# A change to a kernel

A Trainium2 kernel in raw Bass. Each change is traced through the code before it is run; then its result is given, and at the end why.

## The inputs

From the reference program:

~~~python
D_MODEL = 1024
BATCH = 1
SEQ = 2048
DEPTH = 1
GRID_W = 64
CTX_LEN = 256
D_MIX = D_MODEL
D_CONF = D_MIX // 4
D_SC = D_MIX // 4
GLA_HEADS = 4
GLA_DK = D_MIX // 4 // GLA_HEADS
GLA_DV = D_MIX // 2 // GLA_HEADS
GLA_RANK = 16
GLA_TAU = 16.0
GLA_CHUNK = 32
CONF_K = 31
SC_K = 3
N_EXPERTS = 16
EC_FACTOR = 2
D_EXPERT = D_MODEL
EPS = 1e-6
CONF_IN = 2 * D_CONF
GLA_QK = GLA_HEADS * GLA_DK
GLA_V = GLA_HEADS * GLA_DV
SC_IN = 3 * D_SC
OFF_Q = CONF_IN
OFF_K = OFF_Q + GLA_QK
OFF_V = OFF_K + GLA_QK
OFF_AF = OFF_V + GLA_V
OFF_AB = OFF_AF + GLA_RANK
OFF_R = OFF_AB + GLA_RANK
OFF_SC = OFF_R + GLA_V
D_IN = OFF_SC + SC_IN
SPLITS = [OFF_Q, OFF_K, OFF_V, OFF_AF, OFF_AB, OFF_R, OFF_SC]
kernel_name = 'hybrid_conformer_gla_shortconv_ec_moe_dit'
_drawn_inputs = setup_inputs
def setup_inputs(seed: int = 0) -> dict:
    key = jax.random.key(seed)
    ks = jax.random.split(key, 32)
    f32 = jnp.float32
    nrm = lambda k, shape, scale: jax.random.normal(k, shape, f32) * scale
    L = DEPTH
    return {
        'x': nrm(ks[0], (BATCH, SEQ, D_MODEL), 1.0),
        'c': nrm(ks[1], (BATCH, D_MODEL), 1.0),
        'ctx': nrm(ks[2], (BATCH, CTX_LEN, D_MODEL), 1.0),
        'c_ctx': nrm(ks[3], (D_MODEL,), 1.0),
        'ada_w': nrm(ks[4], (L, D_MODEL, 6 * D_MODEL), 0.5 * D_MODEL ** -0.5),
        'ada_b': nrm(ks[5], (L, 6 * D_MODEL), 0.02),
        'norm1_w': 1.0 + nrm(ks[6], (L, D_MODEL), 0.02),
        'norm2_w': 1.0 + nrm(ks[7], (L, D_MODEL), 0.02),
        'w_in': nrm(ks[8], (L, D_MODEL, D_IN), D_MODEL ** -0.5),
        'conf_dw_w': nrm(ks[9], (L, CONF_K, D_CONF), CONF_K ** -0.5),
        'conf_dw_b': nrm(ks[10], (L, D_CONF), 0.02),
        'conf_ln_w': 1.0 + nrm(ks[11], (L, D_CONF), 0.02),
        'conf_ln_b': nrm(ks[12], (L, D_CONF), 0.02),
        'gla_wa_f': nrm(ks[13], (L, GLA_RANK, GLA_QK), GLA_RANK ** -0.5),
        'gla_ba_f': nrm(ks[14], (L, GLA_QK), 0.02),
        'gla_wa_b': nrm(ks[15], (L, GLA_RANK, GLA_QK), GLA_RANK ** -0.5),
        'gla_ba_b': nrm(ks[16], (L, GLA_QK), 0.02),
        'gla_gn_w': 1.0 + nrm(ks[17], (L, GLA_V), 0.02),
        'sc_w': nrm(ks[18], (L, SC_K, D_SC), SC_K ** -0.5),
        'sc_b': nrm(ks[19], (L, D_SC), 0.02),
        'w_out': nrm(ks[20], (L, D_MIX, D_MODEL), D_MIX ** -0.5),
        'router_w': nrm(ks[21], (L, D_MODEL, N_EXPERTS), D_MODEL ** -0.5),
        'exp_w1': nrm(ks[22], (L, N_EXPERTS, D_MODEL, D_EXPERT), D_MODEL ** -0.5),
        'exp_w3': nrm(ks[23], (L, N_EXPERTS, D_MODEL, D_EXPERT), D_MODEL ** -0.5),
        'exp_w2': nrm(ks[24], (L, N_EXPERTS, D_EXPERT, D_MODEL), D_EXPERT ** -0.5),
        'final_norm_w': 1.0 + nrm(ks[25], (D_MODEL,), 0.02),
    }
def setup_inputs(seed=0):
    import zlib
    import numpy as np
    out = dict(_drawn_inputs(seed))
    spreads = {}
    factors = {'ctx': 6.679,
     'c_ctx': 8.0,
     'norm1_w': 6.098,
     'norm2_w': 23.129,
     'conf_dw_b': 64.0,
     'conf_ln_w': 200.0,
     'conf_ln_b': 200.0,
     'gla_wa_f': 3.759,
     'gla_ba_f': 64.0,
     'gla_wa_b': 2.969,
     'gla_ba_b': 64.0,
     'gla_gn_w': 64.0,
     'sc_b': 64.0,
     'final_norm_w': 22.204}
    for name, (base, spread) in spreads.items():
        noise = np.random.default_rng([zlib.crc32(name.encode()), seed]).standard_normal(out[name].shape)
        drawn = base * np.exp(spread * noise) if base else spread * noise
        out[name] = __import__('jax').numpy.asarray(drawn.astype(out[name].dtype))
    for name, factor in factors.items():
        out[name] = (out[name] * factor).astype(out[name].dtype)
    return out
~~~

## The kernel

This version passes the check below. Parts that the changes do not touch are left out, as marked.

~~~python
import math
from contextlib import ExitStack
import concourse.bass as bass
from concourse import mybir
F32 = mybir.dt.float32
F32R = mybir.dt.float32r
BF16 = mybir.dt.bfloat16
I32 = mybir.dt.int32
U32 = mybir.dt.uint32
ALU = mybir.AluOpType
ACT = mybir.ActivationFunctionType
AX = mybir.AxisListType
P = 128
D = 1024
KD = D // P
L = 2048
LC = 256
LT = L + LC
NT = L // P
# ... lines 20 to 23 left out
DCONF = 256
HEADS = 4
DK = 64
DV = 128
# ... lines 28 to 33 left out
NE = 16
CAP = 256
# ... lines 36 to 45 left out
def alloc(nc, stack):
    def sb(name, shape, dt=F32):
        return stack.enter_context(nc.sbuf_tensor(name, shape, dt))
    def ps(name, shape, dt=F32):
        return stack.enter_context(nc.psum_tensor(name, shape, dt))
# ... lines 51 to 53 left out
    def link(ins):
        n[0] += 1
        ins.then_inc(sem, 1)
        eng.wait_ge(sem, n[0])
# ... lines 58 to 61 left out
    for _ in range(4):
# ... lines 63 to 66 left out
def phase_input(nc, v, sem):
    with ExitStack() as st:
        sb, ps = alloc(nc, st)
# ... lines 70 to 110 left out
        with nc.Block() as block:
            @block.sync
            def _(sp):
                for dst, src in loads:
                    sp.dma_start(dst, src).then_inc(s_vec, 16)
                for i in range(18):
                    if i >= 6:
                        g = next(n for n, m in enumerate(groups) if i - 6 in m)
                        sp.wait_ge(s_tp, 8 * (g + 1))
                    sp.dma_start(xb[i % 6][:, :], xsrc(i)).then_inc(s_x[i % 6], 16)
            @block.gpsimd
            def _(pool):
                pool.memset(v.ident[:, :], 0.0).then_inc(s_id, 1)
                pool.memset(v.ones[:, :], 1.0).then_inc(s_id, 1)
                pool.memset(v.epsc[:, :], EPS).then_inc(s_id, 1)
                pool.wait_ge(s_id, 3)
                pool.affine_select(out=v.ident[:, :], in_=v.ident[:, :], compare_op=ALU.not_equal, fill=1.0,
                                   base=0, pattern=[[-1, P]], channel_multiplier=1).then_inc(s_id, 1)
                def store(b):
                    if b < FIRST:
                        return
                    pool.wait_ge(s_mev, b + 1)
                    pool.dma_start(v.mods[:, b * 256:(b + 1) * 256], mrow[b % 8][:, :]).then_inc(s_mst, 16)
                for b in range(NBLK):
                    if b >= 3:
                        store(b - 3)
                    if b >= 3:
                        pool.wait_ge(s_mm, b - 2)
                    pool.dma_start(adaw[b % 3][:, :, :],
                                   v.ada_w[0, :, b * 256:(b + 1) * 256].rearrange("(k p) n -> p k n", p=P)
                                   ).then_inc(s_ada[b % 3], 16)
                for b in range(NBLK - 3, NBLK):
                    store(b)
                pool.wait_ge(s_mst, 16 * (NBLK - FIRST))
            @block.tensor
            def _(pe):
                pe.wait_ge(s_vec, 16 * len(loads))
                pe.wait_ge(s_id, 4)
                nc.tensor.transpose(tpb[0][:, 0:NVR], vrow[0:NVR, :], v.ident[0:NVR, 0:NVR]).then_inc(s_vt, 1)
# ... lines 150 to 181 left out
            def _(act):
                act.wait_ge(s_cols, 1)
                nc.scalar.activation(st1[:, :], v.vcol[:, R_C:R_C + 16], ACT.Exp, scale=-1.0).then_inc(s_sexp, 1)
                def squares(g):
                    for i in groups[g]:
# ... lines 187 to 189 left out
                        nc.scalar.activation(junk[:, :], xb[i % 6][:, :], ACT.Square,
                                             accum_out=ssq[:, i:i + 1]).then_inc(s_sq, 1)
# ... lines 192 to 202 left out
                for g in range(len(groups)):
# ... lines 204 to 208 left out
                    for k in range(KD):
# ... lines 210 to 212 left out
                        nc.scalar.activation(hf[n % 4][:, 0:2 * P], tpb[n % 4][:, 0:2 * P], ACT.Identity,
                                             bias=v.shift1[:, s, k:k + 1], scale=v.scale1[:, s, k:k + 1]
# ... lines 215 to 217 left out
            def _(dve):
# ... lines 219 to 248 left out
                nc.vector.scalar_tensor_tensor(v.scale1[:, :, :], modt[:, :, 8:16], 1.0,
                                               v.vcol[:, R_N1:R_N1 + 8].unsqueeze(1).to_broadcast([P, 2, 8]),
                                               ALU.add, ALU.mult).then_inc(s_mod, 1)
# ... lines 252 to 266 left out
def phase_project(nc, v, sem):
# ... lines 268 to 273 left out
    with ExitStack() as st:
        sb, ps = alloc(nc, st)
# ... lines 276 to 294 left out
        last, sent = [None] * 4, [0] * 4
# ... lines 296 to 306 left out
        with nc.Block() as block:
            @block.sync
            def _(sp):
                for i, (col, kind) in enumerate(tiles):
                    m = width(i)
                    if i >= 2:
                        sp.wait_ge(s_lo, i - 1)
                    sp.dma_start(wraw[i % 2][:, :, 0:m],
                                 v.w_in[0, :, col:col + m].rearrange("(k p) n -> p k n", p=P)
                                 ).then_inc(s_w[i % 2], 16)
            @block.gpsimd
            def _(pool):
                for i, (col, kind) in enumerate(tiles):
                    if kind in "ga":
                        continue
                    for n in range(blocks(i)):
                        _, tok, w = area(n)
                        pool.wait_ge(s_ev, before(i) + n + 1)
                        pool.dma_start(v.uT[col:col + width(i), tok:tok + w], stage[slot_of[i, n]][0:width(i), 0:w]
                                       ).then_inc(s_st[slot_of[i, n]], 16)
                for ch in range(2):
                    pool.wait_ge(s_cv, len(taps))
                    pool.dma_start(v.accT[ch * P:(ch + 1) * P, :], acc[:, ch, :]).then_inc(s_acc, 16)
                pool.wait_ge(s_acc, 32)
                for slot in range(4):
                    pool.wait_ge(s_st[slot], 16 * sent[slot])
# ... lines 333 to 361 left out
            def _(dve):
                done = 0
                for i, (col, kind) in enumerate(tiles):
# ... lines 365 to 375 left out
                    if i >= first_conv + 1:
                        share = -(-len(taps) // (n_tiles - first_conv - 2))
                        for t, ch in taps[done:done + share]:
# ... lines 379 to 382 left out
                            if s == 0:
                                nc.vector.tensor_scalar(acc[:, ch, :], zbuf[:, ch, :], wcol,
                                                        v.vcol[:, R_DWB + ch:R_DWB + ch + 1],
                                                        ALU.mult, ALU.add).then_inc(s_cv, 1)
                            else:
                                dve.wait_ge(s_cv, done - 1)
                                lo, hi = max(0, -s), min(GRID_W, GRID_W - s)
                                nc.vector.scalar_tensor_tensor(a3[:, :, lo:hi], z3[:, :, lo + s:hi + s], wcol,
                                                               a3[:, :, lo:hi], ALU.mult, ALU.add).then_inc(s_cv, 1)
# ... lines 392 to 422 left out
def phase_gla(nc, v, sem):
# ... lines 424 to 431 left out
    with ExitStack() as st:
        sb, ps = alloc(nc, st)
        qd, kd = sb("qd", [P, L]), sb("kd", [P, LT])
        vt = [sb(f"vt{i}", [P, LT]) for i in range(2)]
        k1, q1, kc, q4 = ([sb(f"{n}{i}", [P, L]) for i in range(2)] for n in ("k1", "q1", "kc", "q4"))
# ... lines 437 to 460 left out
        S = {n: sem("c_" + n) for n in (
            "wz", "c0", "c1", "const", "wab", "af0", "af1", "z", "ab", "mn", "l", "ln", "sub", "scn", "mg", "d1", "d2",
            "te", "t", "eg", "e1", "e2", "e3", "e4", "k3", "q1", "k1", "q4", "u", "ue", "fw", "bw", "s", "p",
            "o", "oe", "ost0", "ost1", "al", "k", "q", "v0", "v1")}
# ... lines 465 to 469 left out
        with nc.Block() as block:
            @block.gpsimd
            def _(pool):
# ... lines 473 to 482 left out
                pool.affine_select(out=dg[:, :], in_=dg[:, :], compare_op=ALU.not_equal, fill=2.0,
                                   base=0, pattern=[[-1, P]], channel_multiplier=1).then_inc(S["c1"], 1)
                pool.affine_select(out=m_up[:, :], in_=m_up[:, :], compare_op=ALU.is_ge, fill=0.0,
                                   base=0, pattern=[[-1, P]], channel_multiplier=1).then_inc(S["c1"], 1)
                pool.affine_select(out=m_low[:, :], in_=m_low[:, :], compare_op=ALU.is_gt, fill=0.0,
                                   base=0, pattern=[[1, P]], channel_multiplier=-1).then_inc(S["c1"], 1)
# ... lines 489 to 503 left out
            def _(sp):
                def loads(h):
                    wait(sp, "k1", h)
# ... lines 507 to 540 left out
            def _(pe):
# ... lines 542 to 612 left out
                for h in range(HEADS + 2):
# ... lines 614 to 622 left out
                    if y:
# ... lines 624 to 627 left out
                        pe.wait_ge(S["k1"], g + 1)
# ... lines 629 to 633 left out
            def _(act):
# ... lines 635 to 669 left out
                for h in range(HEADS + 2):
                    x, y, g, b = h < HEADS, 0 < h <= HEADS, h - 1, h % 2
                    for n, (o, w) in enumerate(PIECES):
                        if x:
                            act.wait_ge(S["z"], h * NPC + (n + 1))
                            wait(act, "d2", h)
                            nc.scalar.activation(tmp[:, o:o + w], zb[n % 2][:, 0:w], ACT.Abs,
                                                 bias=v.vcol[:, R_BA + h:R_BA + h + 1]).then_inc(S["ab"], 1)
                        if y:
                            turned(g, n)
                    if x:
                        act.wait_ge(S["ab"], NPC * (h + 1))
                        nc.scalar.activation(tmp[:, :], tmp[:, :], ACT.Exp, scale=-1.0).then_inc(S["l"], 1)
                        act.wait_ge(S["l"], h + 1)
                        nc.scalar.activation(tmp[:, :], tmp[:, :], ACT.Ln, bias=1.0).then_inc(S["ln"], 1)
# ... lines 685 to 695 left out
                    if x:
                        act.wait_ge(S["d2"], h + 1)
                        nc.scalar.activation(k3[b][:, :], k3[b][:, :], ACT.Exp, scale=-1.0 / TAU).then_inc(S["e3"], 1)
                        nc.scalar.activation(eg[b][:, :], mg[:, 1, :], ACT.Exp, scale=1.0 / TAU).then_inc(S["eg"], 1)
# ... lines 700 to 703 left out
                        nc.scalar.activation(k1[b][:, :], k1[b][:, :], ACT.Exp, scale=-1.0 / TAU).then_inc(S["e2"], 1)
# ... lines 705 to 707 left out
            def _(dve):
                def decays(h):
# ... lines 710 to 712 left out
                    for n, (o, w) in enumerate(PIECES):
                        dve.wait_ge(S["ab"], h * NPC + (n + 1))
                        nc.vector.tensor_scalar(a[:, o:o + w], zb[n % 2][:, 0:w], v.vcol[:, R_BA + h:R_BA + h + 1],
                                                0.0, ALU.add, ALU.min).then_inc(S["mn"], 1)
# ... lines 717 to 721 left out
                    nc.vector.tensor_tensor_scan(tmp[DK:P, ::-1], begin[DK:P, :], a[DK:P, ::-1], 0.0,
                                                 ALU.mult, ALU.add).then_inc(S["scn"], 1)
# ... lines 724 to 769 left out
                def finish(h):
# ... lines 771 to 776 left out
                    nc.vector.tensor_tensor(k1[b][:, :], k1[b][:, :], kd[:, LC:], ALU.mult).then_inc(S["k1"], 1)
# ... lines 778 to 792 left out
def phase_mix(nc, v, sem):
# ... lines 794 to 796 left out
    with ExitStack() as st:
        sb, ps = alloc(nc, st)
# ... lines 799 to 803 left out
        bank = [[ps(f"bm{j}{i}", [P, 512]) for i in range(NBK)] for j in range(2)]
        S = {n: sem("m_" + n) for n in ("z", "sc", "w0", "w1", "whi", "wlo", "mean", "xm", "sq", "used", "ms", "ln",
                                        "rs", "scale", "cat", "silu", "gated", "mid", "dl", "short")}
# ... lines 807 to 815 left out
        with nc.Block() as block:
            @block.sync
            def _(sp):
                def gates_in(h):
                    sp.wait_ge(S["cat"], NBK * (h - 1))
                    sp.dma_start(sr[h % 2][:, :], v.uT[OFF_R + h * DV:OFF_R + (h + 1) * DV, LC:]
                                 ).then_inc(s_r[h], 16)
                def w_in(*which):
                    for i in which:
                        k, half = pieces[i]
                        if i >= 2:
                            sp.wait_ge(S["wlo"], i - 1)
                        sp.dma_start(wr[i % 2][:, :], v.w_out[0, k * P:(k + 1) * P, half * HALF:(half + 1) * HALF]
                                     ).then_inc(S[f"w{i % 2}"], 16)
                for ch in range(2):
                    sp.dma_start(v.cat[:, ch, :], v.accT[ch * P:(ch + 1) * P, :]).then_inc(S["z"], 16)
                sp.dma_start(v.cat[:, 2, :], v.oT[0:DV, :]).then_inc(s_o[0], 16)
                w_in(*range(8))
                sp.wait_ge(S["short"], 1)
                for j in (1, 2, 0):
                    r = OFF_SC + j * DCONF + P
                    sp.dma_start(scu[:, j, :], v.uT[r:r + P, LC:]).then_inc(S["sc"], 16)
                w_in(8, 9)
                gates_in(2)
                w_in(*range(10, 14))
                gates_in(3)
                w_in(14, 15)
            @block.gpsimd
            def _(pool):
                def gated(ch):
                    pool.wait_ge(S["sc"], 48 * (ch + 1))
                    pool.tensor_tensor(scu[:, 2, :], scu[:, 2, :], scu[:, 1, :], ALU.mult).then_inc(S["gated"], 1)
                def out(ch):
                    pool.wait_ge(S["mid"], ch + 1)
                    y = v.cat[:, 6 + ch, :]
                    pool.tensor_tensor(y, y, scu[:, 0, :], ALU.mult).then_inc(S["short"], 1)
                for ch in range(2):
                    gated(ch)
                    out(ch)
                pool.wait_ge(S["short"], 2)
            @block.tensor
            def _(pe):
                pe.wait_ge(S["z"], 32)
                for n in range(NBK):
                    for ch in range(2):
                        last = nc.tensor.matmul(bank[1][n][:, :], v.ones[:, :], v.cat[:, ch, cols(n)],
                                                start=(ch == 0), stop=(ch == 1))
                    last.then_inc(S["mean"], 1)
                for i, (g, n, ch) in enumerate(squares):
                    pe.wait_ge(S["sq"], i + 1)
                    if g == 1:
                        pe.wait_ge(S["xm"], n + 1)
                    if g >= 2:
                        pe.wait_ge(S["ln"], (g - 2) * NBK + n + 1)
                    last = nc.tensor.matmul(bank[g % 2][n][:, :], v.ones[:, :], sq[i % 2][:, :],
                                            start=(g > 0 or ch == 0), stop=(g > 0 or ch == 1))
                    last.then_inc(S["used"], 1)
            @block.scalar
            def _(act):
# ... lines 875 to 889 left out
                def root(g):
                    for n in range(NBK):
                        act.wait_ge(S["used"], of_group[g][(n + 1) * len(of_group[g]) // NBK - 1] + 1)
                        if g:
                            act.wait_ge(S["scale"], NBK * (g - 1) + n + 1)
                        nc.scalar.activation(rs[n][:, :], bank[g % 2][n][:, :], ACT.Ln, bias=v.epsc[:, :],
                                             scale=1.0 / (DV if g else DCONF)).then_inc(S["ln"], 1)
                    for n in range(NBK):
                        act.wait_ge(S["ln"], NBK * g + n + 1)
                        nc.scalar.activation(rs[n][:, :], rs[n][:, :], ACT.Exp, scale=-0.5).then_inc(S["rs"], 1)
                for j in (1, 2, 0):
                    r = OFF_SC + j * DCONF
                    act.dma_start(scu[:, j, :], v.uT[r:r + P, LC:]).then_inc(S["sc"], 16)
# ... lines 903 to 916 left out
                for ch in range(2):
                    nc.scalar.activation(v.cat[:, ch, :], v.cat[:, ch, :], ACT.Silu,
                                         bias=v.vcol[:, R_LNB + ch:R_LNB + ch + 1],
                                         scale=v.vcol[:, R_LNW + ch:R_LNW + ch + 1]).then_inc(S["silu"], 1)
                act.wait_ge(S["silu"], 2)
            @block.vector
            def _(dve):
                link = linker(dve, S["dl"])
# ... lines 925 to 930 left out
                def short(ch):
# ... lines 932 to 935 left out
                    link(nc.vector.tensor_scalar(y, xh, w(1), v.vcol[:, R_SCB + ch:R_SCB + ch + 1], ALU.mult, ALU.add))
                    link(nc.vector.scalar_tensor_tensor(y[:, 1:], xh[:, :L - 1], w(0), y[:, 1:], ALU.mult, ALU.add))
                    nc.vector.scalar_tensor_tensor(y[:, :L - 1], xh[:, 1:], w(2), y[:, :L - 1],
                                                   ALU.mult, ALU.add).then_inc(S["mid"], 1)
                for n in range(NBK):
                    dve.wait_ge(S["mean"], n + 1)
                    z = v.cat[:, 0:2, cols(n)]
                    mean = bank[1][n][:, :].unsqueeze(1).to_broadcast([P, 2, NB])
                    nc.vector.scalar_tensor_tensor(z, mean, -1.0 / DCONF, z, ALU.mult, ALU.add).then_inc(S["xm"], 1)
                for g in range(GROUPS):
                    for i in w_of_group[g][:2]:
                        w_low(i)
                    for n in range(NBK):
                        dve.wait_ge(S["rs"], NBK * g + n + 1)
                        if g == 0:
                            z = v.cat[:, 0:2, cols(n)]
                            nc.vector.tensor_tensor(z, z, rs[n][:, :].unsqueeze(1).to_broadcast([P, 2, NB]),
                                                    ALU.mult).then_inc(S["scale"], 1)
                        else:
                            nc.vector.scalar_tensor_tensor(
                                v.cat[:, 1 + g, cols(n)], v.cat[:, 1 + g, cols(n)], v.vcol[:, R_GN + g - 1:R_GN + g],
                                rs[n][:, :], ALU.mult, ALU.mult).then_inc(S["scale"], 1)
                    if g:
                        dve.wait_ge(s_r[g - 1], 16)
                        for n in range(NBK):
                            dve.wait_ge(S["scale"], NBK * g + n + 1)
# ... lines 962 to 968 left out
def phase_out(nc, v, sem):
    with ExitStack() as st:
        sb, ps = alloc(nc, st)
# ... lines 972 to 980 left out
        rw = sb("rw", [P, KD, NE])
        ssq, msq, rst, nt = (sb("o_" + n, [P, NT]) for n in ("ssq", "msq", "rst", "nt"))
        nmax, esum, erec = (sb("o_" + n, [P, NT]) for n in ("nmax", "esum", "erec"))
        by = [ps(f"by{i}", [P, D]) for i in range(2)]
        bt = [ps(f"bt{i}", [P, 512]) for i in range(2)]
        bl = [ps(f"bl{i}", [P, 512]) for i in range(2)]
        S = {n: sem("d_" + n) for n in (
            "m", "ab", "n2", "rw", "x0", "x1", "chi", "clo", "y", "yr",
            "x2", "sq", "h2", "x2s0", "x2s1", "h2s0", "h2s1", "t", "te", "lg", "nm", "ex", "dl")}
        with nc.Block() as block:
# ... lines 991 to 996 left out
            def _(sp):
                for t in range(NT):
                    if t >= 2:
                        sp.wait_ge(S[f"x2s{t % 2}"], 16 * (t // 2))
                    sp.dma_start(xt[t % 2][:, :], v.x[0, t * P:(t + 1) * P, :]).then_inc(S[f"x{t % 2}"], 16)
                    if t >= 1:
                        store(sp, t - 1)
                store(sp, NT - 1)
                for i in range(2):
                    sp.wait_ge(S[f"x2s{i}"], 8 * NT)
                    sp.wait_ge(S[f"h2s{i}"], 8 * NT)
            @block.gpsimd
            def _(pool):
                pool.dma_start(mb[:, :, :], v.mods[0, 2 * D:5 * D].rearrange("(j n) -> j n", n=D)
                               .partition_broadcast(P)).then_inc(S["m"], 16)
                pool.dma_start(ab[:, :, :], v.ada_b[0, 2 * D:5 * D].rearrange("(j n) -> j n", n=D)
                               .partition_broadcast(P)).then_inc(S["ab"], 16)
                pool.dma_start(n2[:, :], v.norm2_w[0].partition_broadcast(P)).then_inc(S["n2"], 16)
                pool.dma_start(rw[:, :, :], v.router_w[0].rearrange("(k p) e -> p k e", p=P)).then_inc(S["rw"], 16)
            @block.tensor
            def _(pe):
                def turn(t):
                    pe.wait_ge(S["h2"], t + 1)
                    for b in range(2):
                        if t >= 1:
                            pe.wait_ge(S["te"], 2 * (t - 1) + b + 1)
                        for j in range(4):
                            k = 4 * b + j
                            last = nc.tensor.transpose(bt[b][:, j * P:(j + 1) * P], h2[t % 2][:, k * P:(k + 1) * P],
                                                       v.ident[:, :])
                        last.then_inc(S["t"], 1)
                def route(t):
# ... lines 1029 to 1033 left out
                    for k in range(KD):
                        last = nc.tensor.matmul(bl[t % 2][:, 0:NE], h2t[:, k, :], rw[:, k, :],
# ... lines 1036 to 1056 left out
            def _(act):
# ... lines 1058 to 1062 left out
                def norm(t):
                    act.wait_ge(S["x2"], t + 1)
                    nc.scalar.activation(h2[t % 2][:, :], xt[t % 2][:, :], ACT.Square,
                                         accum_out=ssq[:, t:t + 1]).then_inc(S["sq"], 1)
# ... lines 1067 to 1072 left out
                def expo(t):
                    act.wait_ge(S["nm"], t + 1)
                    nc.scalar.activation(v.aff[:, t, :], bl[t % 2][:, 0:NE], ACT.Exp, bias=nmax[:, t:t + 1],
                                         accum_out=esum[:, t:t + 1]).then_inc(S["ex"], 1)
# ... lines 1077 to 1092 left out
            def _(dve):
                link = linker(dve, S["dl"])
# ... lines 1095 to 1102 left out
                link(nc.vector.tensor_tensor(mb[:, :, :], mb[:, :, :], ab[:, :, :], ALU.add))
                dve.wait_ge(S["n2"], 16)
                link(nc.vector.scalar_tensor_tensor(mb[:, 2, :], mb[:, 2, :], 1.0, n2[:, :], ALU.add, ALU.mult))
                def soft_max(t):
                    dve.wait_ge(S["lg"], t + 1)
                    nc.vector.tensor_reduce(nmax[:, t:t + 1], bl[t % 2][:, 0:NE], AX.X, ALU.max, negate=True
                                            ).then_inc(S["nm"], 1)
                def normalise(t):
                    dve.wait_ge(S["ex"], t + 1)
                    link(nc.vector.reciprocal(erec[:, t:t + 1], esum[:, t:t + 1]))
                    link(nc.vector.tensor_scalar(v.aff[:, t, :], v.aff[:, t, :], erec[:, t:t + 1], None, ALU.mult))
                for t in range(NT):
# ... lines 1115 to 1121 left out
                    nc.vector.tensor_tensor(xt[t % 2][:, :], xt[t % 2][:, :], yt[:, :], ALU.add).then_inc(S["x2"], 1)
                    dve.wait_ge(S["sq"], t + 1)
                    link(nc.vector.tensor_scalar(msq[:, c], ssq[:, c], 1.0 / D, EPS, ALU.mult, ALU.add))
                    rsqrt(nc, link, rst[:, c], msq[:, c], nt[:, c])
                    link(nc.vector.scalar_tensor_tensor(h2[t % 2][:, :], xt[t % 2][:, :], rst[:, c], mb[:, 2, :],
                                                        ALU.mult, ALU.mult))
                    nc.vector.tensor_tensor(h2[t % 2][:, :], h2[t % 2][:, :], mb[:, 1, :], ALU.add).then_inc(S["h2"], 1)
                    if t >= 2:
                        soft_max(t - 2)
                    if t >= 3:
                        normalise(t - 3)
                soft_max(NT - 2)
                normalise(NT - 3)
                soft_max(NT - 1)
                normalise(NT - 2)
                normalise(NT - 1)
# ... lines 1138 to 1151 stand in the diff
        part, tile0 = sb("part", [P, 1]), sb("tile0", [P, NT])
        hot = [sb(f"hot{i}", [P, NT, CAP], BF16) for i in range(2)]
        lst = sb("lst", [P, NE, 2, 5])
# ... lines 1155 to 1163 stand in the diff
            return ap.unsqueeze(1).to_broadcast(wide)
        with nc.Block() as block:
            @block.sync
            def _(sp):
                for i in range(4):
                    o = 5 * D + i * 256
                    sp.dma_start(adaw[i][:, :, :], v.ada_w[0, :, o:o + 256].rearrange("(k p) n -> p k n", p=P)
                                 ).then_inc(s_ada[i], 16)
# ... lines 1172 to 1177 stand in the diff
                          allow_small_or_imprecise_dtypes=True).then_inc(S["k"], 1)
                pool.iota(part[:, :], pattern=[[0, 1]], base=0, channel_multiplier=1,
                          allow_small_or_imprecise_dtypes=True).then_inc(S["k"], 1)
                pool.iota(tile0[:, :], pattern=[[P, NT]], base=0, channel_multiplier=0,
                          allow_small_or_imprecise_dtypes=True).then_inc(S["k"], 1)
# ... lines 1183 to 1191 stand in the diff
                        last = nc.tensor.matmul(bcnt[:, 0:NE], onesb[:, :], src[:, t, :],
                                                start=(t == 0), stop=(t == NT - 1))
                    last.then_inc(S["c"], 1)
                def ranks(src):
                    nc.tensor.matmul(brank[:, 0:NT * NE], before[:, :], src[:, :, :], start=True, stop=False)
                    for t in range(NT - 1):
                        last = nc.tensor.matmul(brank[:, (t + 1) * NE:NT * NE], onesb[:, :],
# ... lines 1199 to 1207 stand in the diff
                ranks(mask).then_inc(S["rk2"], 1)
                pe.wait_ge(S["sc"], 1)
                for i in range(4):
                    pe.wait_ge(s_ada[i], 16)
                    for k in range(KD):
                        last = nc.tensor.matmul(bgate[i // 2][:, (i % 2) * 256:(i % 2 + 1) * 256], silu_c[:, k, :],
                                                adaw[i][:, k, :], start=(k == 0), stop=(k == KD - 1))
# ... lines 1215 to 1221 stand in the diff
                                                    hot[e % 2][:, t, s * P:(s + 1) * P], val[:, t, e, :],
                                                    start=(t == 0), stop=(t == NT - 1))
                    last.then_inc(S["li"], 1)
            @block.vector
# ... lines 1226 to 1257 stand in the diff
                rank3 = brank[:, 0:NT * NE].rearrange("p (t e) -> p t e", e=NE)
                link(nc.vector.tensor_tensor(t0[:, :, :], rank3, spread(need[:, :]), ALU.is_lt))
                link(nc.vector.tensor_tensor(t0[:, :, :], t0[:, :, :], eq[:, :, :], ALU.mult))
                link(nc.vector.tensor_tensor(gt[:, :, :], gt[:, :, :], t0[:, :, :], ALU.add))
                nc.vector.tensor_copy(mask[:, :, :], gt[:, :, :]).then_inc(S["sel"], 1)
                link(nc.vector.tensor_copy(val[:, :, :, 2], v.aff[:, :, :]))
                link(nc.vector.tensor_tensor(t0[:, :, :], v.aff[:, :, :], val[:, :, :, 2], ALU.subtract))
                link(nc.vector.tensor_copy(val[:, :, :, 3], t0[:, :, :]))
                link(nc.vector.tensor_tensor(val[:, :, :, 4], t0[:, :, :], val[:, :, :, 3], ALU.subtract))
                link(nc.vector.tensor_copy(val[:, :, :, 0], tile0[:, :].unsqueeze(2).to_broadcast(wide)))
                nc.vector.tensor_scalar(val[:, :, :, 1], val[:, :, :, 0], 0.0, part[:, 0:1], ALU.mult, ALU.add
# ... lines 1269 to 1278 stand in the diff
                link(nc.vector.tensor_copy(lst[:, :, :, :], blist[:, 0:NE * 10].rearrange(
                    "p (e s c) -> p e s c", s=2, c=5)))
                link(nc.vector.tensor_tensor(v.tok[:, :, :], lst[:, :, :, 0], lst[:, :, :, 1], ALU.add))
                link(nc.vector.tensor_tensor(v.gate[:, :, :], lst[:, :, :, 2], lst[:, :, :, 3], ALU.add))
                link(nc.vector.tensor_tensor(v.gate[:, :, :], v.gate[:, :, :], lst[:, :, :, 4], ALU.add))
                dve.wait_ge(S["gate"], 1)
                dve.wait_ge(S["b2"], 16)
                for i in range(2):
                    c = slice(i * 512, (i + 1) * 512)
                    last = nc.vector.tensor_tensor(v.gate2[:, c], bgate[i][:, :], bias2[:, c], ALU.add)
                link(last)
def phase_experts(nc, v, sem):
    NI, NR = 24, 4
    FD = KD
    with ExitStack() as st:
        sb, ps = alloc(nc, st)
# ... lines 1295 to 1298 left out
        xt_hi, xt_lo = sb("xt_hi", [P, KD, CAP], F32R), sb("xt_lo", [P, KD, CAP], F32R)
        ht_hi, ht_lo = sb("ht_hi", [P, FD, CAP], F32R), sb("ht_lo", [P, FD, CAP], F32R)
        sil = [sb(f"sil{i}", [P, CAP]) for i in range(2)]
        hft = [sb(f"hft{i}", [P, CAP]) for i in range(2)]
# ... lines 1303 to 1306 left out
        bh = [ps(f"bh{i}", [P, 512]) for i in range(2)]
        bt = [ps(f"ebt{i}", [P, 512]) for i in range(2)]
        by = [ps(f"eby{i}", [P, 512]) for i in range(4)]
        S = {n: sem("e_" + n) for n in (
            "hi", "lo", "pe", "sg", "hf", "hh", "hl", "t", "xh", "xl", "ye", "g0", "g1", "sc0", "sc1", "sf", "gi", "si", "ps", "cy")}
# ... lines 1312 to 1334 left out
        def loop(eng, body):
            body(0, True, False)
            with eng.Fori(1, NE - 1) as e:
                body(e, False, False)
            body(NE - 1, False, True)
        with nc.Block() as block:
            @block.sync
            def _(sp):
                for key in order:
                    load(sp, 0, key)
                with sp.Fori(1, NE) as e:
                    for key in order:
                        sp.wait_ge(S["lo"], e * NI - (NI - 1 - last_item[key]))
                        load(sp, e, key)
            @block.gpsimd
            def _(pool):
                def carry(n):
                    wait(pool, S["cy"], n)
                    pool.tensor_tensor(pause[:, 1:2], pause[:, 0:1], pause[:, 0:1], ALU.add).then_inc(S["cy"], 1)
# ... lines 1354 to 1372 left out
                def scatter(s):
                    pool.indirect_dma_start(out=v.x2d, out_offset=bass.IndirectOffsetOnAxis(ap=sidx[s][:, :], axis=0),
                                            in_=yo[s][:, :], in_offset=None, compute_op=ALU.add
                                            ).then_inc(S[f"sc{s}"], 16)
                pool.memset(pause[:, :], 0.0).then_inc(S["ps"], 1)
                pool.wait_ge(S["ps"], 1)
# ... lines 1379 to 1383 left out
                for s in range(2):
                    pool.wait_ge(S["si"], 2 * NE - 1 + s)
                    pool.wait_ge(S["ye"], 4 * NE - 2 + 2 * s)
                    scatter(s)
                for s in range(2):
                    pool.wait_ge(S[f"sc{s}"], 16 * NE)
            @block.tensor
            def _(pe):
                def turn(e, j):
# ... lines 1393 to 1396 left out
                    for k in range(4):
                        last = nc.tensor.transpose(bt[j % 2][:, k * P:(k + 1) * P],
                                                   xs[s][:, (k0 + k) * P:(k0 + k + 1) * P], v.ident[:, :])
                    last.then_inc(S["t"], 1)
                def body(e, first, last_e):
                    pe.wait_ge(S["xl"], e * 4 + 4)
                    for f in range(FD):
                        wait(pe, S["hf"], e * FD + (f - 1))
                        for m in range(2):
                            n = 2 * f + m
                            pe.wait_ge(S["lo"], e * NI + (n + 1))
                            for k in range(KD):
                                c = slice(k * P, (k + 1) * P)
                                last = mm3(nc, bh[f % 2][:, m * CAP:(m + 1) * CAP], shi[n % NR][:, c], slo[n % NR][:, c],
# ... lines 1411 to 1435 left out
            def _(act):
# ... lines 1437 to 1442 left out
                def silu(e, f):
                    act.wait_ge(S["pe"], e * NI + (2 * f + 2))
                    nc.scalar.activation(sil[f % 2][:, :], bh[f % 2][:, 0:CAP], ACT.Silu).then_inc(S["sg"], 1)
# ... lines 1446 to 1474 left out
            def _(dve):
# ... lines 1476 to 1479 left out
                def hid(e, f):
                    dve.wait_ge(S["sg"], e * FD + (f + 1))
                    nc.vector.tensor_tensor(hft[f % 2][:, :], sil[f % 2][:, :], bh[f % 2][:, CAP:2 * CAP], ALU.mult
# ... lines 1483 to 1493 left out
                def index(dst, e, s, signal):
                    nc.vector.tensor_scalar(dst[s][:, :], v.tok[:, :, s][:, bass.ds(e, 1)], 0.0, None, ALU.add
                                            ).then_inc(signal, 1)
                def result(e, second):
                    dve.wait_ge(S["pe"], e * NI + NI)
                    wait(dve, S["sf"], e)
                    for s in range(2):
                        index(sidx, e, s, S["si"])
                        for half in range(2):
                            w = slice(half * 512, (half + 1) * 512)
                            nc.vector.scalar_tensor_tensor(yo[s][:, w], by[2 * s + half][:, :],
                                                           v.gate[:, :, s][:, bass.ds(e, 1)], v.gate2[:, w],
# ... lines 1506 to 1532 left out
                result(NE - 1, False)
def phase_final(nc, v, sem):
    with ExitStack() as st:
        sb, ps = alloc(nc, st)
        xf = sb("xf", [P, NT, D])
        fw = sb("fw", [P, D])
        junk = ps("fjunk", [P, D])
        ssq, msq, rst, nt = (sb("f_" + n, [P, NT]) for n in ("ssq", "msq", "rst", "nt"))
        s_x = [sem(f"f_x{t}") for t in range(NT)]
        s_fw, s_sq, s_dl, s_y, s_st = (sem("f_" + n) for n in ("fw", "sq", "dl", "y", "st"))
        with nc.Block() as block:
            @block.sync
            def _(sp):
                sp.dma_start(fw[:, :], v.final_norm_w.partition_broadcast(P)).then_inc(s_fw, 16)
                for t in range(NT):
                    sp.dma_start(xf[:, t, :], v.x2d[t * P:(t + 1) * P, :]).then_inc(s_x[t], 16)
                for t in range(NT):
                    sp.wait_ge(s_y, t + 1)
                    sp.dma_start(v.out0[0, t * P:(t + 1) * P, :], xf[:, t, :]).then_inc(s_st, 16)
                sp.wait_ge(s_st, 16 * NT)
            @block.scalar
            def _(act):
                for t in range(NT):
                    act.wait_ge(s_x[t], 16)
                    if t:
                        act.wait_ge(s_sq, t)
                    nc.scalar.activation(junk[:, :], xf[:, t, :], ACT.Square, accum_out=ssq[:, t:t + 1]
                                         ).then_inc(s_sq, 1)
            @block.vector
            def _(dve):
                link = linker(dve, s_dl)
                def roots(g):
                    c = slice(4 * g, 4 * g + 4)
                    dve.wait_ge(s_sq, 4 * g + 4)
                    link(nc.vector.tensor_scalar(msq[:, c], ssq[:, c], 1.0 / D, EPS, ALU.mult, ALU.add))
                    rsqrt(nc, link, rst[:, c], msq[:, c], nt[:, c])
                dve.wait_ge(s_fw, 16)
                for t in range(NT):
                    if t % 4 == 0:
                        roots(t // 4)
                    nc.vector.scalar_tensor_tensor(xf[:, t, :], xf[:, t, :], rst[:, t:t + 1], fw[:, :],
                                                   ALU.mult, ALU.mult).then_inc(s_y, 1)
def trunk_kernel(nc, v, stages):
# ... lines 1576 to 1583 left out
    with ExitStack() as keep:
        sb, ps = alloc(nc, keep)
        v.ident = sb("ident", [P, P])
# ... lines 1587 to 1600 left out
        v.aff = sb("aff", [P, NT, NE])
        v.tok, v.gate = sb("tok", [P, NE, 2]), sb("gate", [P, NE, 2])
# ... lines 1603 to 1619 left out
_OUTS = [((1, 2048, 1024), 'float32')]
_SCRATCH = {'mods': (2, 5 * D), 'uT': (D_IN, LT), 'accT': (2 * P, L), 'oT': (HEADS * DV, L), 'h2d': (L, D), 'x2d': (L, D)}
def kernel(**inputs):
# ... lines 1623 to 1640 left out
    got = tuple(r.results[0][f"out_{i}_dram"] for i in range(len(_OUTS)))
    return got[0]
~~~

## The check

Each version is built for the chip and then run in the instruction-level simulator with its race detector on. The run must end, and the outputs must be finite and agree with the reference within bounds. A version can fail by a data race, a semaphore race, a deadlock, NaN or inf, wrong values, a read of memory that it has not written, or a refusal by the build. The simulator fills memory that was never written with NaN and refuses most reads of bytes that still belong to an earlier tile.

## Change 1, to the kernel above

~~~diff
--- before.py
+++ after.py
@@ -1138,14 +1138,21 @@
 def phase_route(nc, v, sem):
     with ExitStack() as st:
         sb, ps = alloc(nc, st)
-        thr, cand, bit = sb("thr", [P, NE], I32), sb("cand", [P, NE], I32), sb("bit", [P, NE], I32)
-        got = sb("got", [P, NE], I32)
+        afft = sb("afft", [P, 2 * P])
+        thr, cand, bits, inc = sb("thr", [P, 1], I32), sb("cand", [P, 3], I32), sb("bits", [P, 3], I32), sb("inc", [P, 1], I32)
+        part_count = sb("part_count", [P, 3], BF16)
+        got, steps = sb("got", [P, 3]), sb("steps", [P, 1])
+        over = sb("over", [P, 3, 2 * P], BF16)
+        thr_wide, thr_e = sb("thr_wide", [P, P]), sb("thr_e", [P, NE])
+        apart, same = sb("apart", [P, P], I32), sb("same", [P, P], BF16)
         mask = sb("mask", [P, NT, NE], BF16)
         eq = sb("eq", [P, NT, NE], BF16)
         gt = sb("gt", [P, NT, NE])
         need = sb("need", [P, NE])
         t0 = sb("t0", [P, NT, NE])
-        place = sb("place", [P, NT, NE])
+        place, minus = sb("place", [P, NT, NE]), sb("minus", [P, NT, NE])
+        far = [sb(f"far{i}", [P, CAP], BF16) for i in range(2)]
+        TD, TP = 10, 13
         onesb, before = sb("onesb", [P, P], BF16), sb("before", [P, P], BF16)
         slots = sb("slots", [P, CAP], BF16)
         val = sb("val", [P, NT, NE, 5], BF16)
@@ -1155,9 +1162,10 @@
         adaw = [sb(f"r_adaw{i}", [P, KD, 256]) for i in range(4)]
         silu_c, bias2 = sb("silu_c", [P, KD, P]), sb("bias2", [P, D])
         bgate = [ps(f"bgate{i}", [P, 512]) for i in range(2)]
+        bthr = ps("bthr", [P, 512])
         bcnt, brank, blist = ps("bcnt", [P, 512]), ps("brank", [P, 512]), ps("blist", [P, 512])
         S = {n: sem("r_" + n) for n in (
-            "k", "k1", "m", "c", "dl", "e", "rk", "sel", "rk2", "hot", "li", "v", "b2", "sc", "gate")}
+            "k", "k1", "m", "c", "dl", "e", "rk", "sel", "rk2", "hot", "li", "v", "b2", "sc", "gate", "ap", "sm", "at", "pc", "cs", "tw", "tt", "n", "pl", "far", "hot_act", "hot_pool")}
         s_ada = [sem(f"r_ada{i}") for i in range(4)]
         wide = [P, NT, NE]
         def spread(ap):
@@ -1172,6 +1180,7 @@
             @block.gpsimd
             def _(pool):
                 pool.dma_start(bias2[:, :], v.ada_b[0, 5 * D:].partition_broadcast(P)).then_inc(S["b2"], 16)
+                pool.iota(apart[:, :], pattern=[[1, P]], base=P, channel_multiplier=-1).then_inc(S["ap"], 1)
                 pool.memset(onesb[:, :], 1.0).then_inc(S["k"], 1)
                 pool.memset(before[:, :], 1.0).then_inc(S["k"], 1)
                 pool.iota(slots[:, :], pattern=[[1, CAP]], base=1, channel_multiplier=0,
@@ -1183,9 +1192,35 @@
                 pool.wait_ge(S["k"], 5)
                 pool.affine_select(out=before[:, :], in_=before[:, :], compare_op=ALU.is_gt, fill=0.0, base=0,
                                    pattern=[[1, P]], channel_multiplier=-1).then_inc(S["k1"], 1)
+                pool.wait_ge(S["pl"], 1)
+                for e in range(NE):
+                    if e >= 2:
+                        pool.wait_ge(S["li"], e - 1)
+                    for t in range(TD, TP):
+                        pool.tensor_scalar(hot[e % 2][:, t, :], slots[:, :], place[:, t, e:e + 1], None,
+                                           ALU.is_equal).then_inc(S["hot_pool"], 1)
+            @block.scalar
+            def _(act):
+                act.wait_ge(S["k"], 5)
+                act.wait_ge(S["pl"], 1)
+                for e in range(NE):
+                    if e >= 2:
+                        act.wait_ge(S["li"], e - 1)
+                    for t in range(TP, NT):
+                        i = e * (NT - TP) + t - TP
+                        if i >= 2:
+                            act.wait_ge(S["hot_act"], i - 1)
+                        nc.scalar.activation(far[i % 2][:, :], slots[:, :], ACT.Abs, bias=minus[:, t, e:e + 1]
+                                             ).then_inc(S["far"], 1)
+                        act.wait_ge(S["far"], i + 1)
+                        nc.scalar.activation(hot[e % 2][:, t, :], far[i % 2][:, :], ACT.Relu, bias=1.0, scale=-1.0
+                                             ).then_inc(S["hot_act"], 1)
             @block.tensor
             def _(pe):
-                pe.wait_ge(S["k1"], 1)
+                for i in range(2):
+                    last = nc.tensor.transpose(bthr[:, i * P:(i + 1) * P],
+                                               v.aff[:, 8 * i:8 * i + 8, :].rearrange("p t e -> p (t e)"), v.ident[:, :])
+                last.then_inc(S["at"], 1)
                 def count(src, ready, n):
                     pe.wait_ge(ready, n)
                     for t in range(NT):
@@ -1199,9 +1234,15 @@
                                                 src[:, t:t + 1, :].to_broadcast([P, NT - 1 - t, NE]),
                                                 start=False, stop=(t == NT - 2))
                     return last
-                with pe.Fori(0, 30) as i:
-                    count(mask, S["m"], i + 1)
-                count(mask, S["m"], 31)
+                pe.wait_ge(S["sm"], 1)
+                with pe.Fori(0, 15) as i:
+                    pe.wait_ge(S["pc"], i * 3 + 3)
+                    nc.tensor.matmul(bcnt[:, 0:3], same[:, :], part_count[:, :], start=True, stop=True
+                                     ).then_inc(S["cs"], 1)
+                pe.wait_ge(S["tw"], 1)
+                nc.tensor.transpose(bthr[:, 0:P], thr_wide[:, :], v.ident[:, :]).then_inc(S["tt"], 1)
+                pe.wait_ge(S["k1"], 1)
+                count(mask, S["m"], 1)
                 pe.wait_ge(S["e"], 1)
                 ranks(eq).then_inc(S["rk"], 1)
                 pe.wait_ge(S["sel"], 1)
@@ -1215,7 +1256,9 @@
                 last.then_inc(S["gate"], 1)
                 pe.wait_ge(S["v"], 1)
                 for e in range(NE):
-                    pe.wait_ge(S["hot"], NT * (e + 1))
+                    pe.wait_ge(S["hot"], TD * (e + 1))
+                    pe.wait_ge(S["hot_pool"], (TP - TD) * (e + 1))
+                    pe.wait_ge(S["hot_act"], (NT - TP) * (e + 1))
                     for s in range(2):
                         for t in range(NT):
                             last = nc.tensor.matmul(blist[:, (2 * e + s) * 5:(2 * e + s) * 5 + 5],
@@ -1226,32 +1269,45 @@
             def _(dve):
                 nc.vector.tensor_copy(silu_c[:, :, :], v.scol[:, :, 0:1].to_broadcast([P, KD, P])).then_inc(S["sc"], 1)
                 dve.wait_ge(S["k"], 5)
-                nc.vector.memset(thr[:, :], 0).then_inc(S["dl"], 1)
-                nc.vector.memset(bit[:, :], 1 << 29).then_inc(S["dl"], 1)
-                dve.wait_ge(S["dl"], 2)
-                with dve.Fori(0, 30) as i:
-                    base = i * 3 + 2
-                    nc.vector.tensor_tensor(cand[:, :], thr[:, :], bit[:, :], ALU.bitwise_or).then_inc(S["dl"], 1)
-                    dve.wait_ge(S["dl"], base + 1)
-                    nc.vector.tensor_tensor(mask[:, :, :], v.aff[:, :, :], spread(cand[:, :].bitcast(F32)),
-                                            ALU.is_ge).then_inc(S["m"], 1)
-                    nc.vector.tensor_scalar(bit[:, :], bit[:, :], 1, None, ALU.logical_shift_right)
-                    dve.wait_ge(S["c"], i + 1)
-                    nc.vector.tensor_scalar(got[:, :], bcnt[:, 0:NE], CAP - 0.5, None, ALU.is_ge).then_inc(S["dl"], 1)
-                    dve.wait_ge(S["dl"], base + 2)
-                    nc.vector.memset(need[:, 0:1], 0.0)
-                    nc.vector.copy_predicated(thr[:, :], got[:, :], cand[:, :]).then_inc(S["dl"], 1)
-                    dve.wait_ge(S["dl"], base + 3)
-                n = [92]
+                n = [0]
                 def link(ins):
                     n[0] += 1
                     ins.then_inc(S["dl"], 1)
                     dve.wait_ge(S["dl"], n[0])
-                tf = spread(thr[:, :].bitcast(F32))
+                dve.wait_ge(S["ap"], 1)
+                link(nc.vector.tensor_scalar(apart[:, :], apart[:, :], NE - 1, None, ALU.bitwise_and))
+                nc.vector.tensor_scalar(same[:, :], apart[:, :], 0.0, None, ALU.is_equal).then_inc(S["sm"], 1)
+                dve.wait_ge(S["at"], 1)
+                nc.vector.tensor_copy(afft[:, :], bthr[:, 0:2 * P])
+                for j in range(3):
+                    nc.vector.memset(bits[:, j:j + 1], (j + 1) << 28)
+                link(nc.vector.memset(thr[:, :], 0))
+                with dve.Fori(0, 15) as i:
+                    nc.vector.tensor_tensor(cand[:, :], bits[:, :], thr[:, 0:1].to_broadcast([P, 3]), ALU.bitwise_or
+                                            ).then_inc(S["n"], 1)
+                    dve.wait_ge(S["n"], i * 4 + 1)
+                    for j in range(3):
+                        nc.vector.tensor_scalar(over[:, j, :], afft[:, :], cand[:, j:j + 1].bitcast(F32), None,
+                                                ALU.is_ge, ALU.add, accum_out=part_count[:, j:j + 1]
+                                                ).then_inc(S["pc"], 1)
+                    dve.wait_ge(S["cs"], i + 1)
+                    nc.vector.tensor_scalar(got[:, :], bcnt[:, 0:3], CAP - 0.5, None, ALU.is_ge, ALU.add,
+                                            accum_out=steps[:, :]).then_inc(S["n"], 1)
+                    dve.wait_ge(S["n"], i * 4 + 2)
+                    nc.vector.tensor_tensor(inc[:, :], bits[:, 0:1], steps[:, :], ALU.mult).then_inc(S["n"], 1)
+                    dve.wait_ge(S["n"], i * 4 + 3)
+                    nc.vector.tensor_tensor(thr[:, :], thr[:, :], inc[:, :], ALU.bitwise_or)
+                    nc.vector.tensor_scalar(bits[:, :], bits[:, :], 2, None, ALU.logical_shift_right
+                                            ).then_inc(S["n"], 1)
+                    dve.wait_ge(S["n"], i * 4 + 4)
+                nc.vector.tensor_copy(thr_wide[:, :], thr[:, 0:1].bitcast(F32).to_broadcast([P, P])).then_inc(S["tw"], 1)
+                dve.wait_ge(S["tt"], 1)
+                link(nc.vector.tensor_copy(thr_e[:, :], bthr[:, 0:NE]))
+                tf = spread(thr_e[:, :])
                 nc.vector.tensor_tensor(mask[:, :, :], v.aff[:, :, :], tf, ALU.is_gt).then_inc(S["m"], 1)
                 nc.vector.tensor_tensor(gt[:, :, :], v.aff[:, :, :], tf, ALU.is_gt)
                 nc.vector.tensor_tensor(eq[:, :, :], v.aff[:, :, :], tf, ALU.is_equal).then_inc(S["e"], 1)
-                dve.wait_ge(S["c"], 31)
+                dve.wait_ge(S["c"], 1)
                 link(nc.vector.tensor_scalar(need[:, :], bcnt[:, 0:NE], -1.0, float(CAP), ALU.mult, ALU.add))
                 dve.wait_ge(S["rk"], 1)
                 dve.wait_ge(S["e"], 1)
@@ -1269,10 +1325,11 @@
                                         ).then_inc(S["v"], 1)
                 dve.wait_ge(S["rk2"], 1)
                 link(nc.vector.scalar_tensor_tensor(place[:, :, :], rank3, 1.0, gt[:, :, :], ALU.add, ALU.mult))
+                nc.vector.tensor_scalar(minus[:, :, :], place[:, :, :], -1.0, None, ALU.mult).then_inc(S["pl"], 1)
                 for e in range(NE):
                     if e >= 2:
                         dve.wait_ge(S["li"], e - 1)
-                    for t in range(NT):
+                    for t in range(TD):
                         nc.vector.tensor_scalar(hot[e % 2][:, t, :], slots[:, :], place[:, t, e:e + 1], None,
                                                 ALU.is_equal).then_inc(S["hot"], 1)
                 dve.wait_ge(S["li"], NE)
~~~

### Trace

1. The diff, hunk by hunk.
   - Allocation: `got`, `bit` and the 16-wide `thr`/`cand` become per-partition forms; new `afft`, `bits`, `inc`, `part_count` (BF16), `steps`, `over`, `thr_wide`, `thr_e`, `apart`, `same`, `minus`, `far`; `TD, TP = 10, 13`.
   - PSUM and semaphores: one bank `bthr`, twelve new names.
   - Pool: an `apart` iota; one-hot tiles t = 10..12.
   - Scalar: a new program, t = 13..15, through `far`.
   - Tensor: two transposes into `bthr`, a 15-trip loop on `bcnt[:, 0:3]`, a transpose of `thr_wide`, one `count`, three waits per expert.
   - Vector: a 15-trip search, two bits per trip; `minus`; one-hot tiles 0..9.

2. Space. PSUM holds `bgate` 2, `bthr`, `bcnt`, `brank`, `blist`: 6 of 8 banks. `phase_experts` takes 2+2+4 = 8 banks itself, so nothing persistent occupies a bank. SBUF growth is about 6 KiB (`over` 1536 B, `afft`, `minus` and `far` 1024 B each, `thr_wide` and `apart` 512 B each), beside `adaw` 32 KiB and `hot` 16 KiB. That is small. The allocator of semaphores is left out, so their total cannot be formed.

3. Layout of the counts. The transpose of `v.aff[:, 8*i:8*i+8, :]` puts (t e) on 128 partitions and token p on 128 columns. Partition q of `afft` holds expert q mod 16, with 256 values. `apart` is 128 + j - p, from 1 to 255; `& 15` gives 0 exactly when j and p are the same expert. The matmul with symmetric `same` therefore adds the eight partial counts of each expert into every matching partition, 2048 tokens in all.

4. Does BF16 in `part_count` lose a count? Each partition counts at most 256, and BF16 holds every integer to 256. PSUM adds in fp32. The values are exact. Whether the builder objects to a BF16 `accum_out` is not shown by any printed line; it remains a residual risk.

5. Search arithmetic. Trip 0: `bits` = 1, 2, 3 << 28, `thr` = 0. The candidates' counts fall as j rises, so `steps` is 0..3 and `inc = bits[:, 0:1] * steps` is a multiple of one power of two. The fp32 ALU represents at most 3 << 28 exactly. `thr | inc` has disjoint bits. Trip 7: 1, 2, 3 << 14. Trip 14: 1, 2, 3 << 0. Thirty bits are covered, as by the old 30 trips from `1 << 29`. The maximum candidate, 0x3fffffff, is a finite fp32 below 2.

6. Search ordering on Vector. `n` gets one increment from `cand`, one from `got`, one from `inc`, one from the shift: four per trip. Waits are 1, 2, 3, 4 on trip 0; 29..32 on trip 7; 57..60 on trip 14. `cand` is finished before it serves as a pointer scalar, which the Trainium skill's Vector page warns can otherwise be read stale; `steps` is likewise covered by the second wait.
   - Is `thr |= inc` without its own signal exposed? The following shift carries the fourth increment. The Vector queue is strict FIFO and the skill describes a pipeline flush between operations; the waited signal is from the later instruction, so `thr` is written before the next `cand`. The two instructions touch different tensors.
   - `afft` and the `bits` memsets are covered the same way by `link(nc.vector.memset(thr[:, :], 0))`.

7. Search ordering across engines. PE waits `i * 3 + 3` on `pc`: 3, 24, 45, and Vector gives three per trip. Vector waits `cs` at 1, 8, 15.
   - Can the next trip overwrite `part_count` under the matmul? It runs only after `cs >= i + 1`.
   - Can the next matmul hit `bcnt` during `got`? The next `pc` comes after the waits on `n`, hence after `got`. There is no bank conflict.
   - `same` is guarded by `sm`, and `apart` by the link before it.

8. Return of the threshold. `thr_wide[j, i]` = thr[j]; its transpose has thr[j] in column j of every partition. Columns 0..15 are experts 0..15, which `thr_e` copies. The first use of `bthr` was read by the `afft` copy before the loop, and PE waits `tw` before rewriting. `tt` guards the copy out. The skill says an fp32 transpose writes the input dtype uncast, so both transfers keep the bits needed by `is_equal`.

9. Removed waits. The old loop's 31 `m` and `c` values become 1 each: `mask` gives `m` once, `count` gives `c` once, and Vector waits `c` at 1. `n = [92]` becomes 0, and no remaining printed line increments `dl` outside `link`. The moved `k1` wait still stands before `count`, the first use of `onesb`, and before `ranks`. PE's last search matmul and `got` are finished before `tw`, so reuse of `bcnt[:, 0:NE]` is ordered.

10. One-hot shares. `place` is linked before `minus`, and `minus` signals `pl`; both other engines wait for it. Scalar and Pool also wait `k` at 5, which covers `slots`.
    - For t = 13..15, `slots - place` lies in -256..256, integers that BF16 holds after Abs. `Relu(1 - far)` is 1 only at zero and 0 otherwise, so it equals `is_equal`. An unselected token has place 0 and gives distance at least 1.
    - `ACT.Ln, bias=1.0` elsewhere already uses that immediate bias, and `ACT.Abs` is also present. Pool's operands are all in SBUF, which avoids its ban on PSUM.

11. `far` reuse. i runs 0..47. At i = 2 the wait is `hot_act >= 1`, so Relu 0 has finished with `far[0]`; at i = 24 it is 23; at i = 47 it is 46, covering Relu 45. Before each Relu, `far >= i + 1` covers its Abs. Nothing overlaps.

12. `hot` reuse. Vector, Pool and Scalar each wait `li >= e - 1` from e = 2 on. For e = 0 PE waits 10, 3, 3; for e = 8, 90, 27, 27; for e = 15, 160, 48, 48. These equal each engine's cumulative output. Pool's next instruction may start on some cores early, but an instruction signals only after all eight cores finish, and each core is FIFO, so a count of 3(e+1) means all those tiles are written. No cycle exists: the producers for e need only expert e - 2's matmuls. PE's gate work needs only `sc` and `s_ada` besides earlier results.

13. Uninitialised bytes. Every t of `hot` is written by ranges 0..9, 10..12, 13..15. `minus`, `thr_wide`, `thr_e` and `steps` are fully written before use. `v.aff` and `v.ident` come from earlier phases and need no write here.

14. Weighing. The riskiest new access is the unsignalled `thr` update read by the next trip; `dve.wait_ge(S["n"], i * 4 + 4)` after the FIFO successor closes it. The new hand-offs close by count, and the arithmetic is exact. What is left is a builder objection to BF16 accumulation or to the semaphore total, neither supported by a printed line. The forecast is a pass.

Verdict before the run: it passes the check (chance of passing: 77 in 100).

### Result

The version passed the check.

## Why change 1 passed

A near version failed with a data race:

~~~text
RaceCondition: Single-core race (core 0)
WRITE(over) without proper synchronization with prior op WRITE(over) which is DVE instruction #1329, but this WRITE is only synchronized with DVE instructions through #1328.
Prior Instruction I-9625 : DVE TensorScalarPtr wait:S[r_n]>=R[DVE_tmp_9622] out=[dt.bfloat16@over_set:[[256, 128], [1, 256]], dt.bfloat16@part_count_set:[[3, 128], [1, 1]]] in=[dt.float32@afft_set:[[256, 128], [1, 256]], dt.float32@cand_set:[[3, 128], [1, 1]]] op0=AluOpType.is_ge reverse0=False op1=AluOpType.add reverse1=False apply_transpose=False is_tensor_scalar_addr=False is_scalar_tensor_tensor=False is_tensor_tensor_scan=False negate_second_output=False  update:S[r_pc]++1
[cut]
~~~

From that version to this one:

~~~diff
--- before.py
+++ after.py
@@ -1143,5 +1143,5 @@
         part_count = sb("part_count", [P, 3], BF16)
         got, steps = sb("got", [P, 3]), sb("steps", [P, 1])
-        over = sb("over", [P, 2 * P], BF16)
+        over = sb("over", [P, 3, 2 * P], BF16)
         thr_wide, thr_e = sb("thr_wide", [P, P]), sb("thr_e", [P, NE])
         apart, same = sb("apart", [P, P], I32), sb("same", [P, P], BF16)
@@ -1288,5 +1288,5 @@
                     dve.wait_ge(S["n"], i * 4 + 1)
                     for j in range(3):
-                        nc.vector.tensor_scalar(over[:, :], afft[:, :], cand[:, j:j + 1].bitcast(F32), None,
+                        nc.vector.tensor_scalar(over[:, j, :], afft[:, :], cand[:, j:j + 1].bitcast(F32), None,
                                                 ALU.is_ge, ALU.add, accum_out=part_count[:, j:j + 1]
                                                 ).then_inc(S["pc"], 1)
~~~

The weak place is the scratch output of the search: three back-to-back Vector instructions per trip each write `over` and signal only `pc`, with no wait between them. The line that keeps them apart is `over = sb("over", [P, 3, 2 * P], BF16)`, used as `over[:, j, :]`: each j has its own bytes, and `part_count[:, j:j + 1]` is disjoint too.

The near version wrote `over[:, :]` for every j. Its message names WRITE(over) against WRITE(over), the prior being DVE #1329 with the later write synchronized only through #1328. The printed prior waits on `r_n`, so it is likely j = 0 of a trip and the later write likely j = 1. The rule, from the message: two Vector writes of the same bytes need a wait or an explicit drain between them, even though program order separates them.

Reuse of slot j on the next trip is ordered by the code: PE waits `pe.wait_ge(S["pc"], i * 3 + 3)`, its matmul raises `cs`, and Vector waits `dve.wait_ge(S["cs"], i + 1)` before going on. After trip 0 that is 3 signals and `cs` 1; after trip 14, 45 and 15.

The passing run reports nothing against the other hand-offs.

On a chip. No chip run of this version is shown, and a pass in the simulator leaves that open.

The trace in hindsight. The forecast was right. The counts in steps 6, 7, 11 and 12 recompute correctly, and they close the ordering risks that those steps test, within one engine in steps 6 and 11 and across engines in steps 7 and 12. The gap is that no step tests the writes of `over`, which appears only in the list of new tensors in step 1 and the space sum of step 2. Step 14 instead names the unsignalled `thr` update as riskiest; step 6 does close that one, through the later signalled shift. Step 7's `pc` to `cs` chain also orders the reuse of `over` between trips, though it was applied only to `part_count` and `bcnt`. The result settles the doubts about BF16 `accum_out` (step 4) and the unseen semaphore total (step 2): the build accepted both.

To carry over. When an unrolled loop issues several Vector instructions without a wait between them, check that even a main output nobody reads has separate bytes for each, and that a semaphore chain orders its reuse on the next trip.
